# A change to a kernel

A Trainium2 kernel in Tile. Each change is traced through the code before it is run; then its result is given, and at the end why.

## The inputs

From the reference program:

~~~python
D_MODEL = 2048
BATCH = 1
SEQ = 256
DEPTH = 1
CTX_LEN = 256
GRID_W = 64
MLA_HEADS = 8
MLA_Q_RANK = 512
MLA_KV_RANK = 512
MLA_NOPE = 128
MLA_ROPE = 64
MLA_V = 128
MLA_QK = MLA_NOPE + MLA_ROPE
ROPE_BASE = 10000.0
Q_BLOCK = 128
DN_HEADS = 8
DN_DK = 128
DN_DV = 128
DN_CONV = 3
DN_CHUNK = 64
FFN_HIDDEN = 5504
FFN_CONV = 3
EPS = 1e-6
IN_SPLITS = (MLA_Q_RANK, MLA_KV_RANK, MLA_ROPE,
             DN_HEADS * DN_DK, DN_HEADS * DN_DK, DN_HEADS * DN_DV, DN_HEADS * DN_DV,
             2 * DN_HEADS, 2 * DN_HEADS, D_MODEL, D_MODEL)
IN_WIDTH = sum(IN_SPLITS)
kernel_name = 'hybrid_mla_gdn_convglu_dit'
_drawn_inputs = setup_inputs
def setup_inputs(seed: int = 0) -> dict:
    key = jax.random.key(seed)
    ks = jax.random.split(key, 32)
    L, D, H = DEPTH, D_MODEL, DN_HEADS
    f32 = jnp.float32
    def nrm(i, shape, scale):
        return jax.random.normal(ks[i], shape, f32) * scale
    def gain(i, n):
        return 1.0 + 0.01 * jax.random.normal(ks[i], (L, n), f32)
    dt = jnp.exp(jax.random.uniform(ks[20], (L, 2, H), f32, math.log(1e-3), math.log(1e-1)))
    dt_bias = dt + jnp.log(-jnp.expm1(-dt))
    a_log = jnp.log(jax.random.uniform(ks[21], (L, 2, H), f32, 1.0, 16.0))
    return {
        'x': nrm(0, (BATCH, SEQ, D), 1.0),
        'c': nrm(1, (BATCH, D), 1.0),
        'ctx': nrm(2, (BATCH, CTX_LEN, D), 1.0),
        'c_ctx': nrm(3, (D,), 1.0),
        'w_ada': nrm(4, (L, D, 6 * D), 0.5 * D ** -0.5),
        'b_ada': nrm(5, (L, 6 * D), 0.01),
        'norm_mix': gain(6, D),
        'w_in': nrm(7, (L, D, IN_WIDTH), D ** -0.5),
        'q_a_norm': gain(8, MLA_Q_RANK),
        'w_q_b': nrm(9, (L, MLA_Q_RANK, MLA_HEADS * MLA_QK), MLA_Q_RANK ** -0.5),
        'kv_a_norm': gain(10, MLA_KV_RANK),
        'w_kv_b': nrm(11, (L, MLA_KV_RANK, MLA_HEADS * (MLA_NOPE + MLA_V)), MLA_KV_RANK ** -0.5),
        'q_norm': gain(12, MLA_QK),
        'k_norm': gain(13, MLA_QK),
        'w_o_mla': nrm(14, (L, MLA_HEADS * MLA_V, D), (MLA_HEADS * MLA_V) ** -0.5),
        'dn_conv': nrm(15, (L, DN_CONV, DN_HEADS * (2 * DN_DK + DN_DV)), DN_CONV ** -0.5),
        'dn_a_log': a_log,
        'dn_dt_bias': dt_bias,
        'dn_o_norm': gain(16, DN_DV),
        'w_o_dn': nrm(17, (L, DN_HEADS * DN_DV, D), (DN_HEADS * DN_DV) ** -0.5),
        'w_out': nrm(18, (L, D, D), D ** -0.5),
        'norm_ffn': gain(19, D),
        'w_ffn_up': nrm(22, (L, D, 2 * FFN_HIDDEN), D ** -0.5),
        'ffn_conv': nrm(23, (L, FFN_CONV, FFN_HIDDEN), FFN_CONV ** -0.5),
        'w_ffn_down': nrm(24, (L, FFN_HIDDEN, D), FFN_HIDDEN ** -0.5),
    }
def setup_inputs(seed=0):
    import zlib
    import numpy as np
    out = dict(_drawn_inputs(seed))
    spreads = {}
    factors = {'ctx': 3.594,
     'b_ada': 5.844,
     'norm_mix': 8.0,
     'q_a_norm': 29.332,
     'w_q_b': 4.249,
     'kv_a_norm': 30.094,
     'q_norm': 24.539,
     'k_norm': 28.008,
     'dn_a_log': 2.811,
     'dn_o_norm': 33.951,
     'norm_ffn': 37.729}
    for name, (base, spread) in spreads.items():
        noise = np.random.default_rng([zlib.crc32(name.encode()), seed]).standard_normal(out[name].shape)
        drawn = base * np.exp(spread * noise) if base else spread * noise
        out[name] = jnp.asarray(drawn.astype(out[name].dtype))
    for name, factor in factors.items():
        out[name] = (out[name] * factor).astype(out[name].dtype)
    return out
~~~

## The kernel

This version passes the check below. Parts that the changes do not touch are left out, as marked.

~~~python
from contextlib import ExitStack
import concourse.bass as bass
import concourse.tile as tile
from concourse import mybir
from concourse.masks import make_identity
from concourse._compat import with_exitstack
F32 = mybir.dt.float32
F32R = mybir.dt.float32r
AF = mybir.ActivationFunctionType
ALU = mybir.AluOpType
AX = mybir.AxisListType
PSUM = bass.MemoryType.PSUM
DRAM = bass.MemoryType.DRAM
P = 128
D = 2048
KD = D // P
T = 256
HEADS = 8
FF = 5504
NFF = FF // P
EPS = 1e-6
NEG = -1.0e9
N1 = 3
G3 = 96 + 256 * N1
GR = 1024
GH = 512
NR = 5
NH = 6
AD = 0.55
GD0 = 2
SC = 7500
ON = 3000
CA = 3000
# ... lines 34 to 43 stand in the diff
R0 = 1.3
R1 = 1.0
ADB = 4000
SCALE = 192.0 ** -0.5
@with_exitstack
def hybrid_block(ctx: ExitStack, tc: tile.TileContext, io, dbg=None):
    nc = tc.nc
    act, dve, pool, sync = nc.scalar, nc.vector, nc.gpsimd, nc.sync
    class Ordered:
        def __init__(self, engine):
            self.engine, self.pinned = engine, False
        def __getattr__(self, name):
            f = getattr(self.engine, name)
            def issue(*a, **k):
                i = f(*a, **k)
                if self.pinned:
                    tc.keep_in_program_order(i)
                return i
            return issue
    pe, oact, odve = (Ordered(e) for e in (nc.tensor, nc.scalar, nc.vector))
    osync = Ordered(nc.sync)
    oact.pinned = odve.pinned = osync.pinned = True
    def pool_(name, bufs, side="left"):
        return tc.tile_pool(name=name, bufs=bufs, side=side, reuse_waits="tile")
    const = ctx.enter_context(pool_("const", 1))
    ad = ctx.enter_context(pool_("ad", 1))
    hp = ctx.enter_context(pool_("hp", 1))
    wr = ctx.enter_context(pool_("wr", 2))
    psm = ctx.enter_context(tc.tile_pool(name="psm", bufs=4, space=PSUM))
    psa = ctx.enter_context(tc.tile_pool(name="psa", bufs=4, space=PSUM))
    dram = ctx.enter_context(tc.tile_pool(name="dram", bufs=1, space=DRAM))
    def dump(name, ap):
        if dbg is not None and name in dbg:
            sync.dma_start(dbg[name], ap)
    ident = const.tile([P, P], F32, name="ident")
    make_identity(nc, ident)
    ones = const.tile([P, 1], F32, name="ones")
    dve.memset(ones, 1.0)
    onesr = const.tile([P, P], F32R, name="onesr")
# ... lines 83 to 97 stand in the diff
        act.copy(hi, raw)
        dve.tensor_tensor(out=lo, in0=raw, in1=hi, op=ALU.subtract)
    def raw_w(src):
        n = src.shape[1]
        raw = wr.tile([P, GR], F32, tag="raw", name="raw", bufs=NR)[:, :n]
        sync.dma_start(raw, src)
        return raw
    def load_w(src):
        g = []
        for o in range(0, src.shape[1], GR):
            raw = raw_w(src[:, o : min(o + GR, src.shape[1])])
            for i in range(0, raw.shape[1], GH):
                n = min(GH, raw.shape[1] - i)
                hi = wp.tile([P, GH], F32R, tag="whi", name="whi", bufs=NH)[:, :n]
                lo = wp.tile([P, GH], F32R, tag="wlo", name="wlo", bufs=NH)[:, :n]
                split(raw[:, i : i + n], hi, lo)
                g.append((hi, lo))
        return lambda o, m=P: tuple(w[:, o % GH : o % GH + m] for w in g[o // GH])
    def lazy_w(src):
        cur = [None, None]
        def W(o, m=P):
            if cur[0] != o // GR:
                cur[:] = o // GR, load_w(src[:, o // GR * GR : min(o // GR * GR + GR, src.shape[1])])
            return cur[1](o % GR, m)
        return W
    def mm_hl(ps, M, w, x, first, last):
        hi, lo = w
        xf = x.rearrange("p a b -> p (a b)")
        if last and not first:
            pe.matmul(ps[:M, :T], lo, x[:, 0, :], start=False, stop=False)
            pe.matmul(ps[:M, :], hi, xf, start=False, stop=True)
        else:
            pe.matmul(ps[:M, :], hi, xf, start=first, stop=False)
            pe.matmul(ps[:M, :T], lo, x[:, 0, :], start=False, stop=last)
    def col_sum(out, x, w, start=True, stop=True):
        for j in range(4):
            js = slice(32 * j, 32 * j + 32)
            pe.matmul(out[js], x[:, js], w, start=start, stop=stop)
    def rsq(pl, out, in_, n):
        pool.tensor_tensor(out=out, in0=in_, in1=half.broadcast_to([P, n]), op=ALU.pow)
    def row_diag(pl, r, n):
        rh = pl.tile([P, n], F32R, tag="rb_h", name="rb_h")
        rl = pl.tile([P, n], F32, tag="rb_l", name="rb_l")
        dve.tensor_copy(rh, r)
        dve.tensor_tensor(out=rl, in0=r, in1=rh, op=ALU.subtract)
        idb = ident.unsqueeze(1).broadcast_to([P, n, P])
        dgs = []
        for v in (rh, rl):
            dg = pl.tile([P, n, P], F32R, tag="rb_d", name="rb_d", bufs=2)
            dve.tensor_tensor(out=dg, in0=idb, in1=v.unsqueeze(2).broadcast_to([P, n, P]), op=ALU.mult)
            dgs.append(dg)
        return dgs
    def row_spread(ps, dgs, n):
        for k, dg in enumerate(dgs):
            pe.matmul(ps[:, : n * P], onesr, dg.rearrange("p a b -> p (a b)"), start=k == 0, stop=k == 1)
    def row_bcast(pl, ps, r, n):
        row_spread(ps, row_diag(pl, r, n), n)
    class Rms:
        def __init__(self, pl, K, ns):
            self.pl, self.K, self.n, self.k = pl, K, 2 * ns, 0
            self.ss = psa.tile([P, 4], F32, tag="aux", name="ss")
        def add(self, *xs):
            sq = self.pl.tile([P, 2, T], F32, tag="sq", name="sq")
            for s, x in enumerate(xs):
                act.activation(sq[:, s], x, AF.Square)
            self.add_sq(sq)
        def add_sq(self, sq):
            sqf = sq.rearrange("p a b -> p (a b)")
            for t in range(self.n):
                col_sum(self.ss[:, t : t + 1], sqf[:, t * P : (t + 1) * P], ones[:, 0:1], self.k == 0 and t == 0, self.k == self.K - 1 and t == self.n - 1)
            self.k += 1
        def finish(self, mul, out):
            n, pl = self.n, self.pl
            ms = pl.tile([P, 4], F32, tag="ms", name="ms", bufs=1)[:, :n]
            dve.tensor_scalar(out=ms, in0=self.ss[:, :n], scalar1=mul, scalar2=EPS, op0=ALU.mult, op1=ALU.add)
            rsq(pl, ms, ms, n)
            bc_ps = psa.tile([P, 512], F32, tag="aux", name="bc_ps")
            for t in range(n):
                pe.matmul(bc_ps[:, t * P : t * P + P], ms[:, t : t + 1].broadcast_to([P, P]), ident, start=True, stop=True)
            if out is not None:
                act.copy(out.rearrange("p a b -> p (a b)"), bc_ps[:, : n * P])
            return bc_ps
    def rms_bcast(pl, K, src, mul, out):
        r = Rms(pl, K, len(src(0)))
        for k in range(K):
            r.add(*src(k))
        r.finish(mul, out)
    class Side:
        def __init__(self, gen):
            self.gen, self.owed = gen, 0
        def __call__(self, ns):
            self.owed += ns
            while self.gen is not None and self.owed > 0:
                cost = next(self.gen, None)
                if cost is None:
                    self.gen = None
                else:
                    self.owed -= cost
        def finish(self):
            self(1 << 60)
    adaT = const.tile([P, 64], F32, name="adaT")
    def ada_rest():
        def load(i):
            w = wr.tile([P, GR], F32, tag="raw", name="rawa", bufs=NR)
            c, n = divmod(i, 32)
            sync.dma_start(w, io["wada2"][c, (n // 16 + c) % 2, n % 16])
            return w
        parts = ad.tile([P, 2, 16], F32, name="parts")
        half, ahead = None, load(0)
        for i in range(128):
# ... lines 208 to 218 stand in the diff
                ahead = load(i + 1)
            dve.tensor_tensor_reduce(out=w, in0=w, in1=sch, scale=1.0, scalar=0.0, op0=ALU.mult, op1=ALU.add, accum_out=parts[:, h, j : j + 1])
            if n == 31:
                cs = slice(16 * c, 16 * c + 16)
                dve.tensor_tensor(out=adaT[:, cs], in0=parts[:, 0], in1=parts[:, 1], op=ALU.add)
                dve.tensor_tensor(out=adaT[:, cs], in0=adaT[:, cs], in1=bada[:, 32 + 16 * c : 48 + 16 * c], op=ALU.add)
                ada.done = c + 1
            yield 1300
    pH = ctx.enter_context(ExitStack())
    ph = pH.enter_context(pool_("ph", 1, "right"))
    xl = hp.tile([P, KD, T], F32, tag="x16", name="xl")
    mid = ctx.enter_context(pool_("mid", 1))
    pA = ctx.enter_context(ExitStack())
    pa = pA.enter_context(pool_("pa", 1))
    pA2 = ctx.enter_context(ExitStack())
    pa2 = pA2.enter_context(pool_("pa2", 2))
    scb = pa.tile([P, 2, D], F32, name="scb")
    shs = pa.tile([P, KD, 2], F32, name="shs")
    aas = pa.tile([P, KD, 2], F32, name="aas")
    b1 = pa.tile([P, KD], F32, name="b1")
    cv = pa.tile([P, KD, 2], F32, name="cv")
    act.dma_start(cv, io["cv"])
    xc = pa.tile([P, KD, T], F32, name="xc")
    th = pa.tile([P, KD, 2], F32, name="cth")
    act.activation(th, cv, AF.Tanh, scale=0.5)
    sc = const.tile([P, KD, 2], F32, name="sc")
    dve.scalar_tensor_tensor(out=sc, in0=th, scalar=1.0, in1=cv, op0=ALU.add, op1=ALU.mult)
    dve.tensor_scalar(out=sc, in0=sc, scalar1=0.5, scalar2=None, op0=ALU.mult)
    dve.scalar_tensor_tensor(out=b1, in0=bada[:, 16:32], scalar=1.0, in1=nmix, op0=ALU.add, op1=ALU.mult)
    csf = pa.tile([P, KD, 32], F32, name="csf")
    pool.memset(csf, 0.0)
    for s in range(2):
        dve.tensor_copy(csf[:, :, s], sc[:, :, s])
    sel = pa.tile([P, 3], F32, name="sel")
    act.dma_start(sel, io["sel"])
    def spread(s, q):
        bp = psm.tile([P, 4, P], F32, tag="mm", name="scp")
        for j in range(4):
            pe.matmul(bp[:, j], sc[:, 4 * q + j, s : s + 1].broadcast_to([P, P]), ident, start=True, stop=True)
        (oact.copy if s else odve.tensor_copy)(scb[:, s, q * 512 : q * 512 + 512], bp.rearrange("p a b -> p (a b)"))
    Sc = dram.tile([2, P, GR], F32, name="Sc")
    def load_shift(p):
        raws = []
        for m in range(4):
            raws.append(wr.tile([P, GR], F32, tag="raw", name="raw", bufs=NR))
            osync.dma_start(raws[m], io["wadab"][p, m])
        return raws
    def mod_mm(raws):
        amp = psa.tile([P, T + 4], F32, tag="aux", name="amp")
        for m in range(4):
            for j in range(4):
                pe.matmul(amp[32 * j : 32 * j + 32, :T], csf[:, 4 * m + j], raws[m][:, j * T : j * T + T], start=m == 0, stop=m == 3)
        row = pa2.tile([P, T], F32, tag="row", name="row", bufs=1)
        oact.copy(row, amp[:, :T])
        return amp, row
    def mod_cols(p, scale, amp, row):
        for j in range(2):
            col_sum(amp[:, T + 2 * j : T + 2 * j + 2], row[:, j * P : (j + 1) * P], sel[:, :2])
        for j in range(2):
            k = slice(2 * p + j, 2 * p + j + 1)
            out, mul, add = (aas, nmix[:, k], b1[:, k]) if scale else (shs, 1.0, bada[:, k])
            oact.activation(out[:, 2 * p + j], amp[:, T + 2 * j : T + 2 * j + 2], AF.Identity, bias=add, scale=mul)
    def load_scale(k):
        w = pa2.tile([P, D], F32, tag="wt", name="wt", bufs=NW)
        osync.dma_start(w, io["wadas"][k])
        return w
    scm = {}
    def scale_dot(k, s):
        if s == 0:
# ... lines 288 to 295 stand in the diff
        return gr
    def first_hi(k):
        g = [pa2.tile([P, G3], F32R, tag=n, name=n) for n in ("gh", "gl")]
        oact.copy(g[0], grs[k])
        return g
    def h_prep(k, gh, gl):
        late = k and k % 2 == 0 and k // 2 in SCP
        if late:
            odve.tensor_tensor(out=gl, in0=grs.pop(k), in1=gh, op=ALU.subtract)
        for s, xs in enumerate((xl, xc)):
            odve.scalar_tensor_tensor(out=xs[:, k], in0=xs[:, k], scalar=aas[:, k, s : s + 1], in1=(bc if k else bcp)[:, s], op0=ALU.mult, op1=ALU.mult)
        if not late:
            odve.tensor_tensor(out=gl, in0=grs.pop(k), in1=gh, op=ALU.subtract)
        for s, xs in enumerate((xl, xc)):
            oact.activation(H[s][:, k, 0], xs[:, k], AF.Identity, bias=shs[:, k, s : s + 1], scale=1.0)
        for s, xs in enumerate((xl, xc)):
            odve.scalar_tensor_tensor(out=H[s][:, k, 1], in0=xs[:, k], scalar=shs[:, k, s : s + 1], in1=H[s][:, k, 0], op0=ALU.add, op1=ALU.subtract)
    def first_mm(k, gh, gl, a, b):
        for j, (o, m) in list(enumerate(FW))[a:b]:
            hi, lo = gh[:, o : o + m], gl[:, o : o + m]
            for s in range(2):
                ps = first_ps[j][:m, s * T : s * T + T]
                pe.matmul(ps, hi, H[s][:, k, 0], start=k == 0 and s == 0, stop=False)
                pe.matmul(ps, hi, H[s][:, k, 1], start=False, stop=False)
                pe.matmul(ps, lo, H[s][:, k, 0], start=False, stop=k == KD - 1 and s == 1)
    FW = [(0, 96)] + [(96 + P * j, P) for j in range(2 * N1)]
    bc = pa.tile([P, 2, T], F32, name="bc")
    wts, shifts, grs = {}, {}, {}
    def load(*what):
# ... lines 325 to 336 stand in the diff
    def square(s, e, a, b):
        x = (xl, xc)[s][:, a:b]
        if e is oact:
            e.activation(Sq[:, a:b, s], x, AF.Square)
        else:
            e.tensor_tensor(out=Sq[:, a:b, s], in0=x, in1=x, op=ALU.mult)
    def square_sum(q):
        for j in range(4):
            pe.matmul(pss[32 * j : 32 * j + 32], ones.broadcast_to([P, 32]), Sq[:, 4 * q + j].rearrange("p a b -> p (a b)"), start=q == 0, stop=q == 3)
    def scale_mm(p):
# ... lines 347 to 366 stand in the diff
    for n in range(4):
        col_sum(msp[:, n : n + 1], bcf[:, n * P : n * P + P], sel[:, 2:3])
# ... lines 369 to 387 stand in the diff
        0: "w4 w5 g4", 1: "s2 w6 g5", 2: "w7 g6 s3", 3: "g7 w8 w9", 4: "s4 w10 g8", 5: "w11 g9", 6: "g10 s5",
# ... lines 389 to 410 stand in the diff
        if k == 13:
            tc.keep_in_program_order(act.dma_start(Sc.rearrange("h p i -> p h i"), scb[:, 0].rearrange("p (h i) -> p h i", h=2)))
    pe.pinned = False
    for s in range(2):
        dump(f"h{s}", H[s].bitcast(F32))
    def gather(ps, M, out, scale=None):
        act.copy(out, ps[:M, T:])
        dve.tensor_tensor(out=out, in0=ps[:M, :T], in1=out, op=ALU.add)
    pA2.close()
    krd = mid.tile([96, 2, T], F32, tag="krd", name="krd")
    pX = ctx.enter_context(ExitStack())
    dkx = pX.enter_context(pool_("px", 1, "right")).tile([P, 2 * N1, 2, T], F32, name="dkx")
    act.copy(krd.rearrange("p a b -> p (a b)"), first_ps[0][:96])
    for j in range(2 * N1):
        dst = dkx[:, j].rearrange("p a b -> p (a b)")
        if j % 2:
            act.copy(dst, first_ps[1 + j])
        else:
            dve.tensor_copy(dst, first_ps[1 + j])
    pA.close()
    wp = ctx.enter_context(pool_("wp", 2))
    pB = ctx.enter_context(ExitStack())
    pb = pB.enter_context(pool_("pb", 1))
    def proj(src, segs, side=lambda c: None):
        W = load_w(src)
        pss = [psm.tile([P, 512], F32, tag="mm", name="mmp") for _ in segs]
        for k in range(KD):
            for ps, s in zip(pss, segs):
                mm_hl(ps, P, W(k * P), H[s][:, k], k == 0, k == KD - 1)
            side(353 * len(segs))
        return pss
    gd = mid.tile([P, 8, 16], F32, name="gd")
    EG = pb.tile([P, 4, 2, 8, 64], F32, name="EG")
    pG = ctx.enter_context(ExitStack())
    pg = pG.enter_context(pool_("pg", 1))
    pg2 = pG.enter_context(pool_("pg2", 2))
    g2 = pg.tile([96, 8, 2, 64], F32, name="g2")
    for s in range(2):
        kv = krd[64:96, s]
        act.copy(g2[64:96, 4 * s : 4 * s + 4, 0], kv.rearrange("p (s i) -> p s i", i=64))
        act.copy(g2[64:96, 4 * s : 4 * s + 4, 1], kv[:, ::-1].rearrange("p (s i) -> p s i", i=64))
    gps = psa.tile([P, 8, 32], F32, tag="aux", name="gps")
    for st in range(8):
        pe.transpose(gps[:, st], g2[64:96, st].rearrange("p a b -> p (a b)"), ident[64:96, 64:96])
    for d in range(2):
        dve.tensor_copy(gd[64 * d : 64 * d + 64], gps[64 * d : 64 * d + 64, :, 16 * d : 16 * d + 16])
    xg = pg.tile([P, 8, 8], F32, name="xg")
    dve.tensor_tensor(out=xg, in0=gd[:, :, 0:8], in1=off["dt_bias"].unsqueeze(1).broadcast_to([P, 8, 8]), op=ALU.add)
    ax = pg.tile([P, 8, 8], F32, name="ax")
    dve.scalar_tensor_tensor(out=ax, in0=xg, scalar=-1.0, in1=xg, op0=ALU.mult, op1=ALU.max)
    u = pg.tile([P, 8, 8], F32, name="ux")
    act.activation(u, ax, AF.Exp, scale=-1.0)
    u2 = pg.tile([P, 8, 8], F32, name="u2x")
    dve.tensor_scalar(out=u2, in0=u, scalar1=2.0, scalar2=None, op0=ALU.add)
    dve.reciprocal(out=u2, in_=u2)
    z = pg.tile([P, 8, 8], F32, name="zx")
    dve.tensor_tensor(out=z, in0=u, in1=u2, op=ALU.mult)
    w2 = pg.tile([P, 8, 8], F32, name="w2x")
    dve.tensor_tensor(out=w2, in0=z, in1=z, op=ALU.mult)
    pl = pg.tile([P, 8, 8], F32, name="plx")
    dve.tensor_scalar(out=pl, in0=w2, scalar1=1.0 / 15, scalar2=None, op0=ALU.mult)
    for n in (13, 11, 9, 7, 5, 3):
        dve.scalar_tensor_tensor(out=pl, in0=pl, scalar=1.0 / n, in1=w2, op0=ALU.add, op1=ALU.mult)
    dve.scalar_tensor_tensor(out=pl, in0=pl, scalar=1.0, in1=z, op0=ALU.add, op1=ALU.mult)
    dve.tensor_scalar(out=xg, in0=xg, scalar1=0.0, scalar2=None, op0=ALU.max)
    dve.scalar_tensor_tensor(out=xg, in0=pl, scalar=2.0, in1=xg, op0=ALU.mult, op1=ALU.add)
    ea = pg.tile([P, 8], F32, name="ea")
    act.activation(ea, off["a_log"], AF.Exp)
    g = pg.tile([P, 8, 8], F32, name="gx")
    dve.scalar_tensor_tensor(out=g, in0=xg, scalar=-1.0, in1=ea.unsqueeze(1).broadcast_to([P, 8, 8]), op0=ALU.mult, op1=ALU.mult)
    beta = mid.tile([P, 8, 8], F32, name="beta")
    act.activation(beta, gd[:, :, 8:16], AF.Tanh, scale=0.5)
    dve.tensor_scalar(out=beta, in0=beta, scalar1=1.0, scalar2=0.5, op0=ALU.add, op1=ALU.mult)
    gf = g.rearrange("p a b -> p (a b)")
    msk = vectors(pg, "masks", MASKS)
    m_le, m_lt, m_neg = (msk[n] for n in ("m_le", "m_lt", "m_neg"))
    cps = psa.tile([P, 4, 64], F32, tag="aux", name="cps")
    pe.matmul(cps[:, 0], m_le, gf, start=True, stop=True)
    pe.matmul(cps[:, 1], m_lt, gf, start=True, stop=True)
    for d in range(2):
# ... lines 491 to 542 left out
    dve.tensor_scalar(out=conv, in0=off["dn_conv"].rearrange("p (f w) -> p f w", w=3), scalar1=0.5, scalar2=None, op0=ALU.mult)
# ... lines 544 to 632 left out
    def head_inputs(h, side=lambda c: None):
        if h < N1:
            xs = [dkx[:, 2 * h], dkx[:, 2 * h + 1]]
        else:
            xs = []
            for w in ("wdk", "wdv"):
                pss = proj(io[w][h], (0, 1), side)
# ... lines 640 to 643 left out
        ps = proj(io["wdq"][h], (0,), side)[0]
# ... lines 645 to 650 left out
    def chains(*hs):
        for h in hs:
            yield from dn_head(h, *ins.pop(h))
    qax = dkx[:, 0:2].rearrange("p f s t -> p (f s) t")
    pe.pinned = True
    for heads, nxt in (((3, 0), (4, 1)), ((4, 1), (5, 2)), ((5, 2), (6,)), ((6,), (7,)), ((7,), ())):
        main = sum(5650 if h < N1 else 28200 for h in nxt) or 22600
# ... lines 658 to 661 left out
        for h in nxt:
            ins[h] = head_inputs(h, side)
        if not nxt:
            for f in range(4):
                gather(proj(io["wqa"][f], (0,), side)[0], P, qax[:, f])
# ... lines 667 to 696 left out
    def off_diagonal():
# ... lines 698 to 702 left out
        def load(q):
            rs = slice(4 * q, 4 * q + 4)
            uo = pi.tile([P, 4, 32], F32, tag="uo", name="uo", bufs=2)
            sync.dma_start(uo, Uo[:, :, rs].rearrange("g j r i -> (g j) r i"))
            xd = pi.tile([P, 2, 4, 32], F32, tag="xd", name="xd", bufs=2)
            for n in range(2):
                sync.dma_start(xd[:, n], Xq[2 * n, rs].rearrange("r g j c -> (g j) r c"))
            return uo, xd
        ahead = load(0)
        yield OD
        for q in range(8):
            uo, xd = ahead
            if q < 7:
                ahead = load(q + 1)
# ... lines 717 to 734 left out
    def gate_fin(ps, out, fin):
        x = pz.tile([P, T], F32, tag="zx", name="zx")
        gather(ps, P, x)
        if fin is None:
            act.activation(x, x, AF.Tanh, scale=0.5)
# ... lines 740 to 742 left out
    def gate_tiles(jobs):
        for w, f, out, fin in jobs:
            W = lazy_w(io[w][f])
# ... lines 746 to 753 left out
    dve.tensor_scalar(out=onh, in0=off["o_norm"], scalar1=0.5, scalar2=None, op0=ALU.mult)
    def z_fin(x):
        t = pz.tile([P, T], F32, tag="zx", name="zt")
        act.activation(t, x, AF.Tanh, scale=0.5)
        dve.scalar_tensor_tensor(out=x, in0=t, scalar=1.0, in1=x, op0=ALU.add, op1=ALU.mult)
        act.activation(x, x, AF.Copy, scale=onh)
# ... lines 760 to 765 left out
    rope = vectors(pc, "rope", ROPE)
# ... lines 767 to 778 left out
    dve.tensor_tensor(out=qkn, in0=off["qn_n"], in1=off["kn_n"], op=ALU.mult)
# ... lines 780 to 787 left out
    dve.tensor_scalar(out=krf[0:64], in0=krd[0:64], scalar1=off["kn_r"][0:64], scalar2=None, op0=ALU.mult)
    rp = psa.tile([64, T], F32, tag="aux", name="rp")
    pe.matmul(rp, perm[0:64, 0:64], krf[0:64, 0], start=True, stop=True)
    dve.tensor_scalar(out=perm, in0=perm, scalar1=off["qn_r"], scalar2=None, op0=ALU.mult)
# ... lines 792 to 798 left out
    for f in range(4):
        pss = proj(io["wkva"][f], (0, 1))
# ... lines 801 to 832 left out
    def mla_project(b):
        W = lazy_w(io["wkvb"][b])
# ... lines 835 to 868 left out
        def q_tile(j):
# ... lines 870 to 874 left out
            if j < 2:
                act.activation(qts[j][:, 0], qx, AF.Copy, scale=qkn)
# ... lines 877 to 895 left out
        W = lazy_w(io["wqb"][b])
        qts = [pc2.tile([P, 2, T], F32R, tag=f"qt{j}", name="qt") for j in range(3)]
        qsq = pc2.tile([P, 3, T], F32, tag="qsq", name="qsq", bufs=1)
        for _ in sc0:
# ... lines 900 to 902 left out
        for _ in sc1:
# ... lines 904 to 911 left out
        dve.scalar_tensor_tensor(out=qx, in0=qx, scalar=off["qn_r"], in1=cosT, op0=ALU.mult, op1=ALU.mult)
# ... lines 913 to 918 left out
        for t in range(2):
            for j in range(3):
                col_sum(qs[:, t], qsq[:, j, t * P : (t + 1) * P], off["pick"][:, 2 * j : 2 * j + 2], j == 0, j == 2)
# ... lines 922 to 927 left out
    def mla_attend(b):
        kts, bks, V, qts, qm = pairs.pop(b)
        PTs, sx = [], {}
        def scores(h2, t):
# ... lines 932 to 941 left out
            dve.tensor_tensor_reduce(out=s_, in0=bks[h2], in1=sps, scale=1.0, scalar=-3.0e38, op0=ALU.mult, op1=ALU.max, accum_out=mx)
            rqs = qm[:, t, h2 : h2 + 1]
            dve.tensor_scalar(out=nb, in0=mx, scalar1=rqs, scalar2=-1.0, op0=ALU.mult, op1=ALU.mult)
            act.activation(s_, s_, AF.Exp, bias=nb, scale=rqs, accum_out=sm)
            dve.reciprocal(out=sm, in_=sm)
            act.activation(s_, s_, AF.Copy, scale=sm)
# ... lines 948 to 987 left out
    for b in range(4):
        at, pr = mla_attend(b), mla_project(b + 1) if b < 3 else iter(())
        for n in range(7):
            for st in (pr, at):
# ... lines 992 to 994 left out
        for _ in at:
# ... lines 996 to 999 left out
    for _ in range(4 * GD0):
# ... lines 1001 to 1013 left out
    def branch(w, wh, f, ymat, out):
# ... lines 1015 to 1018 left out
        W = load_w(io[w][f])
# ... lines 1020 to 1025 left out
        act.activation(ox, ps[:, T:], AF.Copy, scale=0.5)
# ... lines 1027 to 1166 left out
    for c in scan():
        fill(RE * c)
        ada(ADS * c)
# ... lines 1170 to 1181 left out
    for f in range(KD):
        t2 = pd3.tile([P, T], F32, tag="t2", name="t2")
        for _ in branch("wodn", 1, f, YD, t2):
# ... lines 1185 to 1191 left out
    for f in range(KD):
        W = load_w(io["wout"][f])
# ... lines 1194 to 1196 left out
        if f % 2 == 0:
            xr = pd3.tile([P, 2, T], F32, tag="xr", name="xr")
            sync.dma_start(xr, io["xT"][:, f : f + 2])
# ... lines 1200 to 1206 left out
        ada(WO)
# ... lines 1208 to 1222 left out
    def h2_tile(k):
# ... lines 1224 to 1226 left out
        act.activation(H2[:, k, 0], h, AF.Identity, bias=sh, scale=1.0)
# ... lines 1228 to 1230 left out
    for kq in range(4):
        Ws = [load_w(io[w][f][:, kq * 512 : kq * 512 + 512]) for w, f in ffn[:4]]
# ... lines 1233 to 1245 left out
    fcv = off["ffn_conv"].rearrange("p (f w) -> p f w", w=3)
    dve.tensor_scalar(out=fcv, in0=fcv, scalar1=0.5, scalar2=None, op0=ALU.mult)
    for f in range(NFF):
        xs = []
        for w in ("wgate", "wval"):
            ps = fps.get((w, f))
            if ps is None:
                W = load_w(io[w][f])
# ... lines 1254 to 1270 left out
    for f in range(KD):
        ps = psm.tile([P, 512], F32, tag="mm", name="dps")
        W = load_w(io["wdown"][f])
# ... lines 1274 to 1278 left out
        sync.dma_start(io["out"][f], yx)
# ... lines 1280 to 1282 left out
VECS = [("norm_mix", 16), ("norm_ffn", 16), ("q_a_norm", 4), ("kv_a_norm", 4), ("b_ada", 96), ("dt_bias", 8), ("a_log", 8),
        ("dn_conv", 72),         ("qn_n", 1), ("kn_n", 1), ("qn_r", 1), ("kn_r", 1), ("pick", 6), ("o_norm", 1), ("ffn_conv", 3 * NFF)]
def host(i):
# ... lines 1286 to 1301 left out
    for p in SCP:
# ... lines 1303 to 1305 left out
    kv = [wi[:, o + P * h : o + P * h + P] for h in range(N1) for o in (2112, 3136)]
# ... lines 1307 to 1355 left out
    for n, l in (("vecs", VECS), ("masks", MASKS), ("rope", ROPE)):
        a[n] = np.ascontiguousarray(np.concatenate([v[m] for m, _ in l], 1))
    return a
def kernel(**inputs):
# ... lines 1360 to 1364 left out
    io = {n[3:]: nc.dram_tensor(n, v.shape, mybir.dt.from_np(v.dtype), kind="ExternalInput").ap() for n, v in arrays.items()}
    io["out"] = nc.dram_tensor("out_0", (KD, P, T), F32, kind="ExternalOutput").ap()
    with tile.TileContext(nc) as tc:
        hybrid_block(tc, io)
    r = run_bass_kernel_spmd(nc, [arrays], core_ids=[0])
    return np.ascontiguousarray(r.results[0]["out_0"].reshape(D, T).T)[None]
~~~

## The check

Each version is built for the chip and then run in the instruction-level simulator with its race detector on. The run must end, and the outputs must be finite and agree with the reference within bounds. A version can fail by a data race, a semaphore race, a deadlock, NaN or inf, wrong values, a read of memory that it has not written, or a refusal by the build. The simulator fills memory that was never written with NaN and refuses most reads of bytes that still belong to an earlier tile. Tile gives a tile its slot at its first write; tiles of one tag take their slots in the order in which the code first writes them, while other ready work may be reordered; a deadlock over slots is found when the kernel is built.

## Change 1, to the kernel above

~~~diff
--- before.py
+++ after.py
@@ -34,10 +34,10 @@
 CB = 2000
 CC = 7000
 RE = 1.0
-ADS = 0.3
+ADS = 0.35
 OD = 8000
 OC = 4000
-WO = 2000
+WO = 1500
 IK = 7000
 NW = 4
 SCP = (0, 2, 4, 6)
@@ -83,15 +83,15 @@
     dve.tensor_copy(onesr, ones.broadcast_to([P, P]))
     half = const.tile([P, 1], F32, name="half")
     dve.memset(half, -0.5)
-    def vectors(pl, name, names, queue=sync):
+    def vectors(pl, name, names):
         t = pl.tile([P, io[name].shape[1]], F32, name=name)
-        queue.dma_start(t, io[name])
+        sync.dma_start(t, io[name])
         pos, d = 0, {}
         for nm, n in names:
             d[nm] = t[:, pos : pos + n]
             pos += n
         return d
-    off = vectors(const, "vecs", VECS, act)
+    off = vectors(const, "vecs", VECS)
     nmix, nffn, qan, kvan = off["norm_mix"], off["norm_ffn"], off["q_a_norm"], off["kv_a_norm"]
     bada = off["b_ada"]
     def split(raw, hi, lo):
@@ -208,11 +208,11 @@
             c, n = divmod(i, 32)
             h, j = (n // 16 + c) % 2, n % 16
             if h != half:
-                for _ in range(2 if i else 0):
+                for _ in range(1 if i else 0):
                     yield 1300
                 half, sch = h, ad.tile([P, GR], F32, tag="sch", name="sch")
                 sync.dma_start(sch, Sc[h])
-                for _ in range(4):
+                for _ in range(3):
                     yield 1300
             w = ahead
             if i < 127:
@@ -288,8 +288,8 @@
             scm[k] = pa2.tile([P, 2], F32, tag="scm", name="scm")
         junk = ad.tile([P, D], mybir.dt.bfloat16, tag="sch", name="junk")
         odve.tensor_tensor_reduce(out=junk, in0=wts[k], in1=scb[:, s], scale=1.0, scalar=0.0, op0=ALU.mult, op1=ALU.add, accum_out=scm[k][:, s : s + 1])
-    def scale_fin(k):
-        oact.activation(aas[:, k], scm.pop(k), AF.Identity, bias=b1[:, k : k + 1], scale=nmix[:, k : k + 1])
+        if s:
+            odve.tensor_scalar(out=aas[:, k], in0=scm.pop(k), scalar1=nmix[:, k : k + 1], scalar2=b1[:, k : k + 1], op0=ALU.mult, op1=ALU.add)
     def load_first(k):
         gr = pa2.tile([P, G3], F32, tag="gr", name="gr", bufs=3)
         osync.dma_start(gr, io["wfirst"][k])
@@ -325,12 +325,11 @@
         for kind, n in what:
             d, f = {"w": (wts, load_scale), "s": (shifts, load_shift), "g": (grs, load_first)}[kind]
             d[n] = f(n)
-    load(("w", 0))
     for q in range(4):
         ks = slice(4 * q, 4 * q + 4)
         osync.dma_start(xl[:, ks], io["xT"][:, ks])
         osync.dma_start(xc[:, ks], io["ctxT"][:, ks])
-    load(("w", 1), ("s", 0), ("g", 0), ("g", 1), ("w", 2))
+    load(("w", 0), ("w", 1), ("s", 0), ("g", 0), ("g", 1), ("w", 2), ("w", 3), ("g", 2))
     pe.pinned = True
     pss = psa.tile([P, 512], F32, tag="aux", name="pss")
     Sq = ph.tile([P, KD, 2, T], F32, tag="h", name="sq")
@@ -347,20 +346,16 @@
         return mod_mm([wts[2 * p + m // 2][:, m % 2 * GR : m % 2 * GR + GR] for m in range(4)])
     for q in range(4):
         spread(0, q)
-    square(0, oact, 0, 4)
-    square(1, odve, 0, 4)
-    for q in range(2):
+        if q % 2:
+            square(0, oact, 2 * q - 2, 2 * q + 2)
+            square(1, odve, 2 * q - 2, 2 * q + 2)
+    for q in range(4):
+        square_sum(q)
         spread(1, q)
-    for q in range(1, 3):
-        square(0, oact, 4 * q, 4 * q + 4)
-        square(1, odve, 4 * q, 4 * q + 4)
-        square_sum(q - 1)
-        spread(1, q + 1)
-    square(0, oact, 12, 16)
-    square(1, odve, 12, 14)
+        if q < 2:
+            square(0, oact, 4 * q + 8, 4 * q + 12)
+            square(1, odve, 4 * q + 8, 4 * q + 12 - 2 * q)
     square(1, oact, 14, 16)
-    for q in range(2, 4):
-        square_sum(q)
     bcf = bc.rearrange("p a b -> p (a b)")
     oact.copy(bcf, pss)
     msp = psa.tile([P, 4], F32, tag="aux", name="msp")
@@ -369,19 +364,18 @@
     ms = pa2.tile([P, 4], F32, tag="ms", name="ms", bufs=1)
     odve.tensor_scalar(out=ms, in0=msp, scalar1=1.0 / D, scalar2=EPS, op0=ALU.mult, op1=ALU.add)
     rsq(pa2, ms, ms, 4)
-    later = scale_mm(0)
     bc_ps = psa.tile([P, 512], F32, tag="aux", name="bc_ps")
     for n in range(4):
         pe.matmul(bc_ps[:, n * P : n * P + P], ms[:, n : n + 1].broadcast_to([P, P]), ident, start=True, stop=True)
     bcp = bc_ps.rearrange("p (a b) -> p a b", a=2)
-    mod_cols(0, True, *later)
+    mod_cols(0, True, *scale_mm(0))
     later = mod_mm(shifts[0])
     mod_cols(0, False, *later)
     H = [hp.tile([P, KD, 2, T], F32R, tag="h", name="h0"), ph.tile([P, KD, 2, T], F32R, tag="h", name="h1")]
     hk = first_hi(0)
     h_prep(0, *hk)
     oact.copy(bc, bcp)
-    load(("s", 1), ("w", 3), ("g", 2), ("g", 3))
+    load(("s", 1), ("g", 3))
     first_ps = [(psm if j < 4 else psa).tile([P, 512], F32, tag="mm" if j < 4 else "aux", name="fp") for j in range(2 * N1 + 1)]
     dots = {0: (2, 2), 1: (3, 3), 3: (6,), 4: (6, 7), 5: (7,), 7: (10,), 8: (10, 11), 9: (11,), 11: (14,), 12: (14, 15), 13: (15,)}
     loads = {
@@ -389,22 +383,26 @@
         7: "g11 w12 w13", 8: "s6 w14 g12", 9: "w15 g13", 10: "g14 s7", 11: "g15",
     }
     for k in range(KD):
+        p, late = k // 2 + 1, k % 2 and k + 1 < KD and (k + 1) // 2 in SCP
+        if k + 1 < KD:
+            nxt = first_hi(k + 1)
+            if not late and k != 1:
+                h_prep(k + 1, *nxt)
+        at = 0 if late else 4 if k == 1 else 2
+        first_mm(k, *hk, 0, at)
         later = None
-        nxt = first_hi(k + 1) if k + 1 < KD else None
-        first_mm(k, *hk, 0, 2)
-        p = (k + 2) // 2
         if k == 1 or k % 2 == 0 and 0 < k < KD - 2:
             later = p, False, *mod_mm(shifts.pop(p))
-        elif k % 2 and k + 1 < KD and (k + 1) // 2 in SCP:
-            later = (k + 1) // 2, True, *scale_mm((k + 1) // 2)
-        first_mm(k, *hk, 2, 4)
+        elif late:
+            later = p, True, *scale_mm(p)
+        first_mm(k, *hk, at, at + 2)
         if later:
             mod_cols(*later)
-        first_mm(k, *hk, 4, 2 * N1 + 1)
+        first_mm(k, *hk, at + 2, 2 * N1 + 1)
         if k + 1 < KD:
-            if k + 1 in scm:
-                scale_fin(k + 1)
-            h_prep(k + 1, *(hk := nxt))
+            if late or k == 1:
+                h_prep(k + 1, *nxt)
+            hk = nxt
         for c in dots.get(k, ()):
             scale_dot(c, int(c in scm))
         load(*((w[0], int(w[1:])) for w in loads.get(k, "").split()))
~~~

### Trace

1. Hunks in diff order.
 - Constants: `ADS` 0.3 to 0.35 and `WO` 2000 to 1500, which pace the side generator.
 - `vectors`: the `queue` argument goes; `vecs` loads on `sync` instead of `act`.
 - `ada_rest`: fewer empty yields, 2 to 1 and 4 to 3, around the `sch` reload.
 - `scale_dot`: `scale_fin` (ScalarE) becomes `odve.tensor_scalar` when `s` is 1; touches `scm`, `aas`, `nmix`, `b1`.
 - Early loads: `w0` after xl/xc, and `w3`, `g2` brought forward; tags `wt` (4), `raw` (5), `gr` (3).
 - Square phase: order of `spread`, `square`, `square_sum`; touches `Sq`, `pss`, `scb`, tag `mm`.
 - `scale_mm(0)` moves after the `bc_ps` matmuls; tag `aux` (4). `load(("s", 1), ("g", 3))` shrinks.
 - Main loop: `first_hi(k + 1)` and most `h_prep(k + 1)` move ahead of `first_mm(k)`; `at` splits the matmuls.

2. Pacing and `vectors`. The yields in `ada_rest` only spend cost; the DMA of `sch`, the `tensor_tensor_reduce` and the release of `w` stay in the same code order. Whether the callers consume all of the generator rests on lines left out. The `vecs` tile has the same shape and name, and its readers depend on the DMA through Tile. The printed calls `vectors(pg, "masks", MASKS)` and `vectors(pc, "rope", ROPE)` pass three arguments, so the shorter signature fits.

3. `scale_dot`. For `dots[0] = (2, 2)` the first call has 2 not in `scm`, so s=0 and column 0 is accumulated; the second has s=1 and accumulates column 1. Only then does `odve.tensor_scalar(out=aas[:, k], in0=scm.pop(k), ...)` run. Are its operands legal? Both scalars, `nmix[:, k : k + 1]` and `b1[:, k : k + 1]`, are [P, 1] fp32 in SBUF, and the Trainium skill's VectorE page requires two such scalars to share a dtype; they do. mult then add by `b1` matches the former scale and bias. The accumulator read-back on the same engine is a tracked dependency through the tile `scm`. This closes.

4. Early loads. Tag `wt`: w0, w1, w2, w3 fill four slots. w4 and w5 come at the end of k=0, after `scale_mm(0)` has read w0 and w1. w6 comes at k=1, after both dots of 2 at k=0; w7 at k=2, after the dots of 3 at k=1. At k=3 w8, w9 follow `scale_mm(2)`, which reads w4, w5. w15 at k=9 follows the last dot of 11. Tag `gr`: g0, g1, g2 fill three slots; g3 follows `h_prep(0)`, the last reader of g0. g4 at k=0 follows `h_prep(1)`; g5 at k=1 follows `h_prep(2)`. Tag `raw`: s0 holds four of five; s1 is loaded after `mod_mm(shifts[0])`. No slot is wanted before its last reader in code order, so no cycle follows here.

5. Square phase, run by hand. `Sq` has indices [k 0..15, s 0..1].
 First loop: q=1 gives `square(0, oact, 0, 4)` and `square(1, odve, 0, 4)`; q=3 gives both for 4..8.
 Second loop, q=0: `square_sum(0)` reads 0..4, written; then both squares for 8..12 (4*0+12-0=12).
 q=1: `square_sum(1)` reads 4..8, written; then s=0 gets 12..16, and s=1 gets 12..14 (4+12-2=14).
 q=2: `square_sum(2)` reads 8..12, written; no square, since `if q < 2` fails.
 q=3: `square_sum(3)` reads `Sq[:, 12]` to `Sq[:, 15]`, both s.
 Who wrote `Sq[:, 14:16, 1]`? The only writer is `square(1, oact, 14, 16)`, which stands after the loop at the outer indentation. In the earlier code it stood before `for q in range(2, 4): square_sum(q)`; the new code has moved the sums ahead of it.

6. Can scheduling put that square first? Dependencies are taken in the order in which the code issues instructions: the matmul is a read and the later activation a write of the same bytes, so the edge is write-after-read and holds the square back until the matmul has read. `pe.pinned = True` and `oact` pinned also keep their queue order. So the matmul for j=2 and j=3 of `square_sum(3)` reads 256 columns each (s=1) that nobody has written, on every schedule.

7. What do those bytes hold? `Sq = ph.tile([P, KD, 2, T], F32, tag="h", name="sq")`; `ph` is the first pool opened on the right side, with one buffer, and `h1` takes the tag only later. No earlier printed tile covers those bytes, so they are never-written memory, NaN in the simulator. The operand is `Sq[:, 14]` flattened to 512 columns, s=1 the upper half; its sums go to `pss[:, 256:512]`, then `bcf`, `msp`, `ms`, and the scale of xc. The fault is a missing write before the read, not a missing wait.

8. `aux` order: pss, msp, bc_ps, amp for scale 0, amp for shift 0, then `first_ps[4..6]`. The fifth takes the slot of pss, freed by `oact.copy(bcf, pss)`. The three fp tiles take three of the four slots of msp, bc_ps and the two amps; bc_ps is last read by `oact.copy(bc, bcp)`, which stands before the loop. That leaves one slot for later amps. Closed.

9. Main loop.
 - k=0: `h_prep(1)` reads aas 1 and shs 1, both from pair 0. at=2 gives 0..2, 2..4, 4..7.
 - k=1: at=4 gives 0..4, 4..6, 6..7; `mod_cols(1, False)` writes shs 2, 3 before `h_prep(2)` at the end, and aas 2 came from the dots of k=0.
 - k=3: late, at=0; `scale_mm(2)` and `mod_cols` write aas 4, 5 before `h_prep(4)`.
 - k=5: `h_prep(6)` runs early; aas 6 comes from the dots of k=4, shs 6 from `mod_cols(3, False)` at k=4.
 - k=13: `h_prep(14)` early; aas 14 from the dots of k=12, shs 14 from pair 7 at k=12.
 - k=14: aas 15 from the dots of k=13.
 - k=15: no `nxt`, and late is false.
 `gh` and `gl` have two slots; writing k+1 reuses k-1, whose matmuls are issued in the previous trip. Closed.

10. Weighing. Loads, slots, PSUM banks and the loop close. One fault remains and is certain on every schedule: `square_sum(3)` reads `Sq[:, 14:16, 1]` before `square(1, oact, 14, 16)` writes it. The expected failure is a read of never-written memory, which carries NaN into the ctx half of the norm; the NaN further on would be its consequence, so a report as NaN is the second possibility.

Verdict before the run: it reads memory that it has not written, or goes out of bounds (chance of passing: 3 in 100).

### Result

The version read memory that it had not written, or went out of bounds.

~~~text
RuntimeError: Attempt to read data for sbuf tensor sq_154 (id: 35) accessed memory that's partially uninitialized
~~~

## Trying a fix

Step 5 found this: the message's `sq_154` is the tile named `sq`, and the uninitialized part is `Sq[:, 14:16, 1]`, read by `square_sum(3)`. The repair must issue `square(1, oact, 14, 16)` before that sum; `elif q == 2` keeps the new interleaving.

~~~diff
--- before.py
+++ after.py
@@ -356,5 +356,6 @@
             square(0, oact, 4 * q + 8, 4 * q + 12)
             square(1, odve, 4 * q + 8, 4 * q + 12 - 2 * q)
-    square(1, oact, 14, 16)
+        elif q == 2:
+            square(1, oact, 14, 16)
     bcf = bc.rearrange("p a b -> p (a b)")
     oact.copy(bcf, pss)
~~~

All 16 tiles of both halves are now squared before their sums: ctx tiles 14 and 15 are written in trip q=2 and read in trip q=3. On the pinned ScalarE queue the square follows the copy of `spread(1, 2)`, which needs only earlier TensorE work, so no cycle arises. No tile is added. The remaining risk is the side generator's pacing by `ADS` and `WO`, whose callers and readers are partly left out. Chance of passing: 87 in 100.

The patched version passed the check.

The pass confirms that the square in trip q=2 cures the fault; the patched version was not run on a chip. No wait beyond the needed one is added for the read. On the pinned ScalarE queue the square now precedes the copy of `spread(1, 3)`, so the change's place for it after the loop is given up. The end of trip q=1 would also do. The pacing hunks were not tested alone.

## Why change 1 failed

The rule comes from the code: a read takes what earlier instructions wrote, and a write issued later cannot supply it. Before the change, the code order of the square and the last two sums gave the read its writer, and Tile its edge.

A chip would be harmed too (not run): the matmuls for j=2 and j=3 would sum leftover SBUF bytes into `pss[64:128, 256:512]`, hence into the norm that scales `xc`.

The trace in hindsight. The forecast was right. Steps 5 and 6 decided it and hold: step 5 by finding the writer behind the loop, step 6 by seeing that the later write cannot be moved ahead of the read. The last point of step 1 is partly false: `first_hi(k + 1)` already stood ahead of `first_mm(k, *hk, 0, 2)` before the change, and only most of the `h_prep(k + 1)` calls move. Nothing in the verdict rests on it.

The result bears out step 7, which took the bytes as never written: the message says uninitialized. It also settles step 10's second possibility, since the read was refused before any NaN was reported. The patched version shares the rest of the change, so its pass supports steps 3, 4, 8 and 9 in the simulator. Step 2 rested in part on left-out callers of the side generator; the pass agrees with it, though no run tested the pacing alone.

To carry over. When a block of calls is folded into a loop and one call stays behind it, list for each index the loop reads the call that writes it, and check that the call stands earlier in the code.
